# A change to a kernel

A Trainium2 kernel in raw Bass. Each change is traced through the code before it is run; then its result is given, and at the end why.

## The inputs

From the reference program:

~~~python
D_MODEL = 1024
BATCH = 1
SEQ = 512
DEPTH = 1
DEC_BATCH = 8
DEC_SEQ = 4
PAST_LEN = 4096
PAGE_SIZE = 128
MLA_HEADS = 8
QK_NOPE_DIM = 64
QK_ROPE_DIM = 32
V_HEAD_DIM = 64
Q_LORA_RANK = 384
KV_LORA_RANK = 256
KV_CACHE_DIM = KV_LORA_RANK + QK_ROPE_DIM
ROPE_THETA = 10000.0
MLA_SCALE = (QK_NOPE_DIM + QK_ROPE_DIM) ** -0.5
Q_BLOCK = 128
LRU_WIDTH = D_MODEL // 2
LRU_BLOCKS = 8
LRU_BLOCK_DIM = LRU_WIDTH // LRU_BLOCKS
LRU_C = 8.0
CONV_WIDTH = 4
MIX_OUT = MLA_HEADS * V_HEAD_DIM + LRU_WIDTH
IN_PROJ_DIM = Q_LORA_RANK + KV_LORA_RANK + QK_ROPE_DIM + 2 * LRU_WIDTH
IN_SPLITS = (Q_LORA_RANK, Q_LORA_RANK + KV_LORA_RANK, Q_LORA_RANK + KV_LORA_RANK + QK_ROPE_DIM,
             Q_LORA_RANK + KV_LORA_RANK + QK_ROPE_DIM + LRU_WIDTH)
N_MEM = 256
MEM_HEADS = 4
MEM_HEAD_DIM = D_MODEL // MEM_HEADS
D_FF = 4 * D_MODEL
EPS = 1e-6
F32 = jnp.float32
kernel_name = "hybrid_mla_rglru_memory_decode_step"
~~~

The reference program's inputs, by name, type and shape:

~~~text
x_prompt: float32 [1, 512, 1024]
x_sample: float32 [8, 4, 1024]
cache_mla: float32 [1, 320, 128, 288]
cache_mem_k: float32 [1, 8, 256, 4, 256]
cache_mem_v: float32 [1, 8, 256, 4, 256]
state_lru_h: float32 [1, 8, 512]
state_conv: float32 [1, 8, 3, 512]
page_table: int32 [8, 32]
mem_prompt: float32 [1, 256, 1024]
norm_mix_g: float32 [1, 1024]
w_in: float32 [1, 1024, 1696]
q_norm_g: float32 [1, 384]
w_q_up: float32 [1, 384, 768]
kv_norm_g: float32 [1, 256]
w_uk: float32 [1, 256, 8, 64]
w_uv: float32 [1, 256, 8, 64]
conv_w: float32 [1, 4, 512]
conv_b: float32 [1, 512]
lru_w_a: float32 [1, 8, 64, 64]
lru_b_a: float32 [1, 512]
lru_w_x: float32 [1, 8, 64, 64]
lru_b_x: float32 [1, 512]
lru_lambda: float32 [1, 512]
w_out: float32 [1, 1024, 1024]
norm_mem_g: float32 [1, 1024]
mem_norm_g: float32 [1, 1024]
w_mem_q: float32 [1, 1024, 1024]
w_mem_k: float32 [1, 1024, 1024]
w_mem_v: float32 [1, 1024, 1024]
w_mem_o: float32 [1, 1024, 1024]
norm_mlp_g: float32 [1, 1024]
w_up: float32 [1, 1024, 4096]
w_down: float32 [1, 4096, 1024]
final_norm_g: float32 [1024]
~~~

## The kernel

This version passes the check below. Parts that the changes do not touch are left out, as marked.

~~~python
import concourse.bass as bass
from concourse import mybir
from contextlib import ExitStack
F32 = mybir.dt.float32
F32R = mybir.dt.float32r
I32 = mybir.dt.int32
U32 = mybir.dt.uint32
ALU = mybir.AluOpType
ACT = mybir.ActivationFunctionType
AX = mybir.AxisListType.X
D, TP, BD, TD = 1024, 512, 8, 4
TS = BD * TD
T = TP + TS
HALF = T // 2
KD = D // 128
# ... lines 16 to 42 left out
T_OUT, T_MQ, T_MO, T_MLP = 44, 52, 60, 68
# ... lines 44 to 50 left out
BANK_OF = (0, 2, 3, 0, 1, 3, 2)
# ... lines 52 to 63 left out
def build(nc, x_prompt, x_sample, cache_mla, cache_mem_k, cache_mem_v, state_lru_h, state_conv, page_table,
# ... lines 65 to 71 left out
    with ctx:
# ... lines 73 to 76 left out
        def at(name, shape, dt, offset):
            return nc.alloc_sbuf_tensor_at(name, shape, dt, offset=offset)
# ... lines 79 to 102 left out
        act_hi = keep("act_hi", [128, KD, T], F32R)
        act_lo = keep("act_lo", [128, KD, T], F32R)
# ... lines 105 to 123 left out
        M0 = P0 + 36864
# ... lines 125 to 172 left out
        nmn = at("nmn", [128, 2], F32, M0 + 37344)
        pTs = at("pTs", [128, 512], F32, M0 + 37440)
        qrc = at("qrc", [128, BD * 32], F32, M0 + 50112)
        ctxn = at("ctxn", [128, 512], F32, M0 + 41792)
        qlat = at("qlat", [128, 2, BD, 32], F32, M0 + 43968)
        qropez = at("qropez", [128, BD, 128], F32, M0 + 46016)
        ps = [at("ps0", [128, 512], F32, M0 + 50112), at("ps1", [128, 512], F32, R0)]
        pick = at("pick", [128, 32], F32, M0 + 52160)
        wuv = at("wuv", [128, 2, 512], F32, COS0)
        ctxh = at("ctxh", [128, NH, CR], F32, Q0)
        pnT = at("pnT", [32, 256], F32, Q0 + 16384)
        ml = at("ml", [32, 2, 9, BD], F32, M0 + 18432)
        wt = at("wt", [32, 9, BD], F32, M0 + 19072)
        mx = at("mx", [32, BD], F32, M0 + 19456)
        wq = at("wq", [128, 18], F32, M0 + 19520)
        wd = at("wd", [128, 16, 32], F32, M0 + 19648)
        fin = at("fin", [128, 2, CR], F32, M0 + 21760)
        ctxa = at("ctxa", [128, 2, BD, 32], F32, M0 + 23808)
        mp = at("mp", [128, 2, M], F32, M0)
        mpT = at("mpT", [128, 2, 2, 512], F32, M0 + 2048)
        kcT = at("kcT", [128, 8, 4, 128], F32, M0)
        kv = [at(f"kv{i}", [128, 2, D], F32, o) for i, o in enumerate(
            [P0 + 8192 * i for i in range(4)] + [M0 + 16384 + 8192 * i for i in range(3)])]
        kv7 = [at(f"kv7{m}", [128, D], F32, o) for m, o in enumerate((P0 + 32768, R0))]
        zq = at("zq", [128, 8, 288], F32, M0 + 40960)
        sps = at("sps", [128, 256], F32, M0 + 50176)
        sctx = at("sctx", [128, 256], F32, M0 + 51200)
        msm = at("msm", [128, 3, 16], F32, M0 + 52224)
        sst = at("sst", [128, 4], F32, M0 + 52416)
        qm = at("qm", [128, KD, T], F32, Q0)
# ... lines 203 to 209 stand in the diff
        b12 = at("b12", [128, 4, HALF], F32, M0 + 43520)
        r1 = at("r1", [128, 4, HALF], F32, M0 + 47872)
        pw_hi = at("pw_hi", [128, 7, 512], F32R, S0)
        pw_lo = at("pw_lo", [128, 7, 512], F32R, S0 + 14336)
        rx_lo = at("rx_lo", [128, 4, 3 * HALF], F32R, S0 + 28672)
        rx = at("rx", [128, 3 * HALF], F32, S0 + 41728)
        praw = [at(f"praw{z}", [128, 2, 2, 512], F32, o) for z, o in enumerate((Q0, S0 + 44992))]
        rx_hi = at("rx_hi", [128, 4, 3 * HALF], F32R, Q0 + 8192)
        yn = at("yn", [128, 5, D], F32, P0)
        gps = ctx.enter_context(nc.psum_tensor("gps", [128, 4, 512], F32))
        aux = ctx.enter_context(nc.psum_tensor("aux", [128, 4, 512], F32))
        ident_in, const_in, vec_in, side_in = sem("ident_in"), sem("const_in"), sem("vec_in"), sem("side_in")
        x_in = [sem(f"x_in{i}") for i in range(5)]
        mem_in = sem("mem_in")
        raw_in = [sem(f"raw_in{i}") for i in range(2)]
        raw_rest = [sem(f"raw_rest{i}") for i in range(2)]
        w_ready, pool_step, w_half, w_hi = sem("w_ready"), sem("pool_step"), sem("w_half"), sem("w_hi")
        tile_done = sem("tile_done")
        tile_free = [sem("tile_free0"), sem("tile_free1")]
        dve_step, act_step = sem("dve_step"), sem("act_step")
        pool_set = sem("pool_set")
        side_T, vec_ok = sem("side_T"), sem("vec_ok")
        xt_T, xt_a, xt_d = sem("xt_T"), sem("xt_a"), sem("xt_d")
        nm_sqa, nm_sum, nm_used, nm_var, nm_rs, nm_t, nm_hi, nm_lo = (
            sem(f"nm_{s}") for s in ("sqa", "sum", "used", "var", "rs", "t", "hi", "lo"))
        nx_hi, nx_lo, nx_sq, nx_acc, nx_ps, nx_var, nx_rt = (
            sem(f"nx_{s}") for s in ("hi", "lo", "sq", "acc", "ps", "var", "rt"))
        mn_a, mn_d, mn_hi, mn_lo = (sem(f"mn_{s}") for s in ("a", "d", "hi", "lo"))
        kr_ok = sem("kr_ok")
        mem_half, mem_T, mem_ev, mem_out = sem("mem_half"), sem("mem_T"), sem("mem_ev"), [sem("mem_out0"), sem("mem_out1")]
        xc_ok, lg_ps, lg_e, lg_r, lg_a, lg_v, lg_s, lg_u = (
            sem(f"lru_{s}") for s in ("conv", "gates", "exp", "sig", "a", "v", "sqrt", "u"))
        gl_sq, gl_z, gl_e, gl_t, gl_hi, gl_lo = (sem(f"gelu_{s}") for s in ("sq", "z", "e", "t", "hi", "lo"))
        tail_ok, tail_ev = sem("tail_ok"), sem("tail_ev")
        sp_a, sp_d = sem("softplus_act"), sem("softplus_dve")
        q_raw, q_swap, q_rope, q_ok = sem("q_raw"), sem("q_swap"), sem("q_rope"), sem("q_ok")
        row_T, row_ev, row_out = sem("row_T"), sem("row_ev"), [sem("row_out0"), sem("row_out1")]
        v_ok, k_rope, k_ok = sem("v_ok"), sem("k_rope"), sem("k_ok")
        at_s, at_nm, at_exp, at_p, at_T, at_pT, at_pv, at_hi, at_lo = (
            sem(f"at_{s}") for s in ("s", "nm", "exp", "p", "T", "pT", "pv", "hi", "lo"))
        wk_T, wk_ev, ql_ps, ql_ok = sem("wk_T"), sem("wk_ev"), sem("ql_ps"), sem("ql_ok")
        page_in = [sem(f"page_in{r}") for r in range(4)]
        g_rope = sem("g_rope")
        idx_ok = sem("idx_ok")
        new_pe, new_dve, new_act = sem("new_pe"), sem("new_dve"), sem("new_act")
        g_T, g_ta, g_td, g_S, g_max, g_exp, g_PT, g_pe, g_V, g_cb = (
            sem(f"g_{s}") for s in ("T", "ta", "td", "S", "max", "exp", "PT", "pe", "V", "cb"))
        fold_pe, fold_dve, fold_act = sem("fold_pe"), sem("fold_dve"), sem("fold_act")
        kv_in = [sem(f"kv_in{i}") for i in range(8)]
        ks_zero, ks_q, ks_T, ks_ea, ks_ed, ks_S, ks_max, ks_exp, ks_p, ks_pT, ks_z, ks_pv, ks_o, ks_hi, ks_lo = (
            sem(f"ks_{s}") for s in ("zero", "q", "T", "ea", "ed", "S", "max", "exp", "p", "pT", "z", "pv", "o",
                                     "hi", "lo"))
        res_ok = sem("res_ok")
        mlp_r, mlp_sq, mlp_hi, mlp_lo = sem("mlp_relu"), sem("mlp_sq"), sem("mlp_hi"), sem("mlp_lo")
        mlp_mix = sem("mlp_mix")
        pair_sum, pair_lo_d, pair_ps, pair_ev, pair_cp = (sem(f"pair_{z}") for z in ("sum", "lo_d", "ps", "ev", "cp"))
        pair_raw, pair_hi, pair_lo_p = raw_rest, w_hi, w_half
        y_T, y_a, y_d, y_out = sem("y_T"), sem("y_a"), sem("y_d"), sem("y_out")
        block = ctx.enter_context(nc.Block())
        def cols(name, i=0):
            o = VEC[name][0] + i
            return vec[:, o:o + 1]
# ... lines 272 to 277 stand in the diff
                    5: raw[:, 1, 1, :], 6: raw[:, 0, 1, :]}[i]
        def low_ready(q, i):
# ... lines 280 to 287 stand in the diff
            return where[:, n, :]
        def steps(ap):
            return ap.rearrange("p (b t) -> p b t", t=TD)
        kp = lambda w: w.rearrange("(k p) n -> p k n", p=128)
        win_v, wmk_v, wmv_v = kp(w_in[0]), kp(w_mem_k[0]), kp(w_mem_v[0])
        wqu_v = w_q_up[0].rearrange("(k p) (h e) -> p k h e", p=128, e=DN + DR)
        wuk_v = w_uk[0].rearrange("(k p) h d -> p k (h d)", p=128)
        wuv_v = w_uv[0].rearrange("(k p) h d -> p k (h d)", p=128)
        wout_v, wmq_v, wmo_v, wup_v = kp(w_out[0]), kp(w_mem_q[0]), kp(w_mem_o[0]), kp(w_up[0])
        wdn_v = w_down[0].rearrange("(g k p) n -> g p k n", p=128, k=KD)
        by_pairs = lambda c: c.rearrange("(p m) h d -> p m (h d)", m=2)
        def kv_of(slot, m):
            return kv[slot][:, m, :] if slot < 7 else kv7[m][:, :]
        rows_of_pages = cache_mla[0].rearrange("a (e k) n -> (a e) (k n)", e=8)
        @block.sync
        def _(sp):
            sp.dma_start(ident[:, :], t_ident).then_inc(ident_in, 16)
            for i in range(4):
                sp.dma_start(xs[:, i, :], x_prompt[0, 128 * i:128 * i + 128, :]).then_inc(x_in[i], 16)
            sp.dma_start(xs[0:TS, 4, :], x_sample.rearrange("b t n -> (b t) n")).then_inc(x_in[4], 16)
            def load_unit(u, src, n):
                if u >= 2:
                    sp.wait_ge(w_ready, u - 1)
                k = src.shape[1]
                sp.dma_start(wraw[:, u % 2, 0:n].rearrange("p (k n) -> p k n", k=k), src).then_inc(raw_in[u % 2], 16)
            for i in range(2):
                load_unit(i, win_v[:, :, IN_COLS[i]:IN_COLS[i] + 128], 1024)
            sp.wait_ge(pool_set, 2)
            for m, w in enumerate((lru_w_a, lru_w_x)):
                pairs = w[0].rearrange("(a two) d e -> two d a e", two=2)
# ... lines 318 to 450 left out
        def _(pool):
# ... lines 452 to 454 left out
            def split(slot, n, k, first_raw, used):
# ... lines 456 to 461 left out
                nc.gpsimd.tensor_tensor(wlo[:, slot, 0:n], wraw[:, slot, 0:n], whi[:, slot, 0:n].bitcast(F32),
                                        ALU.subtract).then_inc(w_ready, 1)
            def split_first():
                pool.wait_ge(raw_in[0], 16)
                for z in range(2):
# ... lines 467 to 470 left out
                    nc.gpsimd.tensor_tensor(wlo[:, 0, part], wraw[:, 0, part], whi[:, 0, part].bitcast(F32),
                                            ALU.subtract).then_inc((w_half, w_ready)[z], 1)
            def split_rest(u):
                slot = u % 2
                pool.wait_ge(raw_in[slot], 16 * (u // 2 + 1))
                for z in range(2):
                    part = slice(512 * z, 512 * z + 512)
                    pool.wait_ge(w_hi, 2 * (u - U_MK) + z + 1)
                    ins = nc.gpsimd.tensor_tensor(wlo[:, slot, part], wraw[:, slot, part],
                                                  whi[:, slot, part].bitcast(F32), ALU.subtract)
# ... lines 481 to 485 left out
            def pair_low(q, i):
                pool.wait_ge(pair_hi, HI_0 + 7 * q + i + 1)
                nc.gpsimd.tensor_tensor(pw_lo[:, i, :], block_of(q, i), pw_hi[:, i, :].bitcast(F32), ALU.subtract
                                        ).then_inc(pair_lo_p, 1)
            for u in range(U_MLP + 8 * GROUPS):
# ... lines 491 to 515 left out
                if u == 2:
                    pool.wait_ge(ident_in, 32)
                    pool.wait_ge(nx_var, 3)
# ... lines 519 to 535 left out
        def _(pe):
            def free_tile(t):
                if t >= 2:
                    pe.wait_ge(tile_free[t % 2], t // 2)
# ... lines 540 to 548 left out
            T_PARTS = (slice(0, HALF), slice(HALF, T))
            def weights(slot, n, w, k, lo, width):
                return (whi, wlo)[w][:, slot, k * n + lo:k * n + lo + width]
            def act_tile(u, t, first=None, src=(act_hi, act_lo)):
# ... lines 553 to 557 left out
                product(lambda a: gps[:, 2 * (t % 2) + a, 0:HALF], KD,
                        lambda w, k: weights(u % 2, 128, w, k, 0, 128),
                        lambda x, k, part: src[x][:, k, part], T_PARTS, first).then_inc(tile_done, 1)
            def norm_sum(j, sq, banks):
                pe.wait_ge(nm_sum, j + 1)
                for a in range(2):
                    mm = nc.tensor.matmul(aux[:, banks[a], 0:HALF], ones[:, :], sq[:, a * HALF:(a + 1) * HALF],
# ... lines 565 to 579 left out
            def all_sum(j):
                pe.wait_ge(nx_acc, 7 * j)
                for a in range(2):
                    mm = nc.tensor.matmul(aux[:, a, 0:HALF], ones[:, :], acc[:, a * HALF:(a + 1) * HALF],
# ... lines 584 to 619 left out
            for i in range(14):
# ... lines 621 to 623 left out
                if i == 1:
                    pe.wait_ge(vec_ok, 2)
                    pe.wait_ge(nx_var, 4)
# ... lines 627 to 639 left out
            def key_rope_swap():
                pe.wait_ge(const_in, 16 * 22)
                pe.wait_ge(nm_var, 2)
                pe.wait_ge(tile_free[0], 4)
                for a in range(2):
                    mm = nc.tensor.matmul(aux[64:96, a, 0:HALF], swap[64:96, :], kr[64:96, a * HALF:(a + 1) * HALF],
# ... lines 646 to 661 left out
            def value_tile(n):
                u, p = U_MK + n, (n - 8) // 2
                pe.wait_ge(w_half, n + 2)
                if n % 2 == 0:
                    pe.wait_ge(tile_free[p % 2], T_MV // 2 + 2 * (p // 2))
# ... lines 667 to 679 left out
            def mem_turn(n):
                pe.wait_ge(tile_free[n % 2], (T_MK + n) // 2 + 1)
# ... lines 682 to 698 left out
            def q_swap_(a):
# ... lines 700 to 702 left out
                for z in range(2):
                    for j in range(4):
                        r = slice(32 * j, 32 * j + 32)
                        mm = nc.tensor.matmul(aux[r, z, 0:HALF], swap[r, :], qr[r, a, z * HALF:(z + 1) * HALF],
# ... lines 707 to 721 left out
            for i in range(6):
# ... lines 723 to 725 left out
                product(lambda a: gps[:, 2 * (t % 2) + a, 0:HALF], 3,
# ... lines 727 to 759 left out
            def absorb():
                pe.wait_ge(wk_ev, 4)
                pe.wait_ge(tile_free[1], (T_UK + 3) // 2 + 1)
# ... lines 763 to 791 left out
            for n in range(4 * H + 5):
# ... lines 793 to 822 left out
                if m >= 0 and m % 2:
# ... lines 824 to 827 left out
                    if m == 9:
                        pe.wait_ge(tile_free[0], (T_UK + 2) // 2 + 1)
# ... lines 830 to 918 left out
            def out_part(i, a, ks):
                for k in ks:
                    for s, (w, x) in enumerate(((0, 0), (1, 0), (0, 1))):
                        mm = nc.tensor.matmul(gps[:, 2 * i + a, 0:HALF], weights(i, 128, w, k, 0, 128),
                                              (act_hi, act_lo)[x][:, k, T_PARTS[a]],
# ... lines 924 to 929 left out
            pe.wait_ge(tile_free[0], T_OUT // 2)
            pe.wait_ge(tile_free[1], T_OUT // 2)
# ... lines 932 to 986 left out
            def key_turn(n):
# ... lines 988 to 992 left out
                elif n % 2 == 0:
                    pe.wait_ge(tile_free[n // 2], T_MO // 2)
# ... lines 995 to 1053 left out
                        pe.wait_ge(at_pT, A_N + m - 1)
                    for mt in range(2):
                        mm = nc.tensor.transpose(aux[:, 2 + m % 2, 128 * mt:128 * mt + 128],
                                                 mp[:, m % 2, 128 * mt:128 * mt + 128], ident[:, :])
                    mm.then_inc(at_T, 1)
                if n == 4 * MH + 2:
                    pe.wait_ge(ks_o, 1)
                    pe.wait_ge(at_exp, A_N + 4 * MH)
                    for dd in range(2):
                        mm = nc.tensor.transpose(aux[:, 1, 128 * dd:128 * dd + 128], sctx[:, 128 * dd:128 * dd + 128],
                                                 ident[:, :])
                    mm.then_inc(ks_pT, 1)
                m = n - 3
                if m >= 0 and m % 4 == 3:
                    h = m // 4
                    pe.wait_ge(at_pT, A_N + m + 1)
                    for dd in range(2):
                        o = 2 * h + dd
                        if o >= 4:
                            pe.wait_ge(at_lo, 4 + o - 3)
                        for mt in range(2):
                            mm = nc.tensor.matmul(gps[:, o % 4, :], memV[:, mt, 128 * o:128 * o + 128],
                                                  mpT[:, h % 2, mt, :], start=(mt == 0), stop=(mt == 1))
                        mm.then_inc(at_pv, 1)
            pe.wait_ge(ks_lo, 1)
            for i in range(8):
                act_tile(U_MO + i, T_MO + i, (lambda k: pe.wait_ge(at_lo, 4 + k + 1)) if i == 0 else None)
            def moving(i, k, lo):
                x, r = (act_hi, act_lo)[lo], (rx_hi, rx_lo)[lo]
                return {0: x[:, k, low], 1: x[:, k, high], 2: r[:, k, HALF:2 * HALF], 3: x[:, 4 + k, low],
# ... lines 1084 to 1090 stand in the diff
                        pe.wait_ge(*low_ready(q, i))
                        if i == 3:
                            pe.wait_ge(pair_cp, q + 1)
                        if i == 5:
                            pe.wait_ge(pair_ev, 7 * q + 2)
                        if i == 6:
                            pe.wait_ge(pair_ev, 7 * q + 1)
                    if p == 0:
                        if i < 2:
                            pe.wait_ge(mlp_lo, 16 * g + 2 * k + i + 1)
                        else:
                            pe.wait_ge(mlp_lo, 16 * g + 8 + 2 * k + (1 if i in (3, 6) else 2))
                    for n, (w, x) in enumerate(((0, 0), (1, 0), (0, 1))):
                        mm = nc.tensor.matmul(out, (pw_hi, pw_lo)[w][:, i, 128 * k:128 * k + 128], moving(i, k, x),
                                              start=(first_use and k == 0 and n == 0), stop=(k == 3 and n == 2),
                                              skip_group_check=True)
                if 3 in ks:
                    mm.then_inc(pair_ps, 1)
            def down_pair(q):
# ... lines 1110 to 1123 stand in the diff
                for i in (2, 3, 4):
                    pair_part(q, i, range(3, 4))
                pair_part(q, 5, range(4))
                pair_part(q, 6, range(4))
# ... lines 1128 to 1135 stand in the diff
                        all_sum(2)
                for p in range(PAIRS):
                    down_pair(4 * g + p)
            def y_turn(i, z):
                n = 128 if i < 4 else TS
                if (i, z) == (3, 1):
                    pe.wait_ge(y_a, 1)
                elif (i, z) == (4, 0):
                    pe.wait_ge(y_a, 2)
                elif (i, z) == (4, 1):
                    pe.wait_ge(y_d, 1)
                for k in range(4):
                    pe.wait_ge(nx_hi, 24 + 4 * z + k + 1)
                    mm = nc.tensor.transpose(y_bank(i, z)[0:n, 128 * k:128 * k + 128],
                                             XG[:, 4 * z + k, 128 * i:128 * i + n], ident[:, :])
                mm.then_inc(y_T, 1)
            pe.wait_ge(nx_var, 6)
            pe.wait_ge(pair_ev, 7 * 15 + 5)
            for i, z in Y_ORDER[:3]:
                y_turn(i, z)
            pe.wait_ge(nx_acc, 20)
            for i in range(5):
                n = 128 if i < 4 else TS
                nc.tensor.matmul(aux[0:n, 3, i:i + 1], acc[:, 128 * i:128 * i + n], ones[:, 0:1],
                                 start=(i == 0), stop=True, skip_group_check=True)
            pe.wait_ge(nx_sq, 5 + 8 * 3)
            for i in range(5):
                n = 128 if i < 4 else TS
                mm = nc.tensor.matmul(aux[0:n, 3, i:i + 1], sqb[1][:, (KD - 1) % 2, 128 * i:128 * i + n], ones[:, 0:1],
                                      start=False, stop=True, skip_group_check=True)
            mm.then_inc(nx_ps, 1)
            pe.wait_ge(pair_ev, 7 * 16)
# ... lines 1168 to 1170 left out
        def _(act):
            count = [0]
            def step(ins):
                count[0] += 1
                ins.then_inc(act_step, 1)
                act.wait_ge(act_step, count[0])
# ... lines 1177 to 1188 left out
            def row_square(i, n):
                act.wait_ge(nx_var, 1)
                if i:
                    act.wait_ge(nx_sq, i)
                nc.scalar.activation(junk[0:n, :], xs[0:n, i, :], ACT.Square, accum_out=rsx[0:n, i:i + 1]
                                     ).then_inc(nx_sq, 1)
            for i in range(5):
                n = 128 if i < 4 else TS
                act.wait_ge(xt_T, 2 * i + 1)
                nc.scalar.copy(XT[:, 0:4, 128 * i:128 * i + n],
# ... lines 1199 to 1203 left out
            def square_of(j, k):
# ... lines 1205 to 1208 left out
                nc.scalar.activation(acc[:, :] if k == 0 else sqb[j > 1][:, k % 2, :], XT[:, k, :], ACT.Square
# ... lines 1210 to 1212 left out
            for k in range(KD):
                if k == 4:
                    act.wait_ge(xt_d, 5)
                raw_hi(act_hi[:, k, :], k, "norm_mix_g")
            for i in range(2, 5):
                row_square(i, 128 if i < 4 else TS)
            act.wait_ge(nx_var, 2)
            nc.scalar.activation(rsx[:, 0:5], rsx[:, 0:5], ACT.Sqrt).then_inc(nx_rt, 1)
            def norm_square(n, src, t):
                act.wait_ge(tile_free[t % 2], t // 2 + 1)
                nc.scalar.activation(sq_qc[:, n, :], src, ACT.Square).then_inc(nm_sqa, 1)
# ... lines 1224 to 1226 left out
            def norm_hi(j, t_of, hi_of, kt):
                for k in range(kt):
                    act.wait_ge(nm_t, NORM_BASE[j] + k + 1)
                    nc.scalar.copy(hi_of(k), t_of(k)).then_inc(nm_hi, 1)
            act.wait_ge(mem_in, 32)
            for m in range(2):
                nc.scalar.activation(mjunk[:, :], xs[:, m, :], ACT.Square, accum_out=nba[:, m:m + 1]).then_inc(mn_a, 1)
# ... lines 1234 to 1248 left out
            def weight_hi(n, z):
# ... lines 1250 to 1259 left out
                nc.scalar.copy(whi[:, u % 2, part], wraw[:, u % 2, part]).then_inc(w_hi, 1)
            def mem_copy(n):
                t = T_MK + n
                act.wait_ge(tile_done, t + 1)
                nc.scalar.copy(memKT[:, n, :], gps[:, 2 * (t % 2), 0:M]).then_inc(tile_free[t % 2], 1)
            def value_copy(p):
# ... lines 1266 to 1268 left out
                nc.scalar.copy(memV[:, :, 256 * p:256 * p + 256], gps[:, 2 * (p % 2):2 * (p % 2) + 2, 0:256]
                               ).then_inc(tile_free[p % 2], 2)
                if p == 3:
                    act.wait_ge(tile_free[0], T_QU // 2)
                    act.wait_ge(tile_free[1], T_QU // 2)
                    act.dma_start(mem_v_out[0, 0].rearrange("(m p) h d -> p m (h d)", p=128), memV[:, :, :]
                                  ).then_inc(y_out, 16)
            def mem_rows(n):
# ... lines 1277 to 1279 left out
                nc.scalar.copy(knat[:, n % 2, :, :], aux[:, 3, 0:M].rearrange("p (m n) -> p m n", m=2)
# ... lines 1281 to 1322 left out
            def gelu_square(w):
                nc.scalar.activation(lt[:, w, :], gate[:, w, :], ACT.Square).then_inc(gl_sq, 1)
# ... lines 1325 to 1327 left out
            def gelu_hi(w):
                act.wait_ge(gl_t, w + 1)
                nc.scalar.copy(act_hi[:, 4 + w, :], lt[:, w, :]).then_inc(gl_hi, 1)
# ... lines 1331 to 1335 left out
            for n in range(1, 17):
# ... lines 1337 to 1349 left out
                if n in (4, 5, 6):
                    if n == 4:
                        act.wait_ge(lg_v, NW)
                        act.wait_ge(tile_free[0], T_MK // 2)
                        act.wait_ge(tile_free[1], T_MK // 2)
# ... lines 1355 to 1366 left out
            nc.scalar.copy(tnat[:, :], aux[0:48, 2, :]).then_inc(tail_ev, 1)
            def row_copy(i):
# ... lines 1369 to 1376 left out
                nc.scalar.copy(dst, aux[0:n, 3, 0:ROW]).then_inc(row_ev, 1)
# ... lines 1378 to 1382 left out
            for i in range(6):
                t = T_QU + i
                act.wait_ge(tile_done, t + 1)
                if i < 2:
                    step(nc.scalar.activation(halves(qr[:, i, :]), gps[:, 2 * (t % 2):2 * (t % 2) + 2, 0:HALF],
                                              ACT.Copy, scale=MLA_SCALE))
                else:
                    for e in range(2):
                        step(nc.scalar.activation(halves(q[0:64, 2 * (i - 2) + e, :]),
                                                  gps[64 * e:64 * e + 64, 2 * (t % 2):2 * (t % 2) + 2, 0:HALF],
                                                  ACT.Copy, scale=MLA_SCALE))
                act.sem_inc(tile_free[t % 2], 1)
# ... lines 1395 to 1399 left out
            for i in range(4):
                t = T_UV + i
                act.wait_ge(tile_done, t + 1)
                step(nc.scalar.copy(vn[:, i, :], gps[:, 2 * (t % 2), :]))
                act.sem_inc(tile_free[t % 2], 1)
                act.sem_inc(v_ok, 1)
            def k_copy(j):
# ... lines 1407 to 1410 left out
                nc.scalar.copy(Kb[0:64, (2 * j) % 4, :], gps[0:64, 2 * (t % 2), :]).then_inc(k_ok, 1)
                nc.scalar.copy(Kb[0:64, (2 * j + 1) % 4, :], gps[64:128, 2 * (t % 2), :]).then_inc(k_ok, 1)
                act.wait_ge(k_ok, 2 * j + 2)
                act.sem_inc(tile_free[t % 2], 1)
# ... lines 1415 to 1417 left out
            for n in range(4 * H + 7):
# ... lines 1419 to 1428 left out
                if 0 <= m < 4 * H:
# ... lines 1430 to 1433 left out
                    nc.scalar.copy(pT[:, m % 2, 0:i + 1, 128 * i:128 * i + 128],
# ... lines 1435 to 1437 left out
                if m >= 0 and m % 8 == 7:
                    j = m // 8
                    act.wait_ge(at_pv, 4 * j + 4)
                    nc.scalar.copy(act_hi[:, j, 0:TP], gps[:, 3 - 3 * (j % 2), :]).then_inc(at_hi, 1)
# ... lines 1442 to 1446 left out
            def turned(n):
                for k in range(8 * n, 8 * n + 8, 2):
                    act.wait_ge(g_T, k + 1)
                    i = k % 8
                    nc.scalar.copy(cT[:, i // 4, 512 * (i % 4):512 * (i % 4) + 512], gps[:, (k + 1) % 4, :]).then_inc(g_ta, 1)
            def keep_ctx(n):
                act.wait_ge(g_V, n + 1)
                nc.scalar.copy(ctxh[:, n, :], aux[:, 3, 0:256]).then_inc(g_cb, 1)
# ... lines 1455 to 1471 left out
            nc.scalar.copy(act_hi[:, 0:4, TP:T], aux[:, 3, 0:4 * TS].rearrange("p (k n) -> p k n", k=4)
                           ).then_inc(fold_act, 1)
            def raw_norm(j, gain):
# ... lines 1475 to 1478 left out
                act.wait_ge(nx_var, 4 + j)
# ... lines 1480 to 1482 left out
            for n in range(0, BD * MH, 2):
# ... lines 1484 to 1486 left out
                nc.scalar.copy(kcT[:, n % 8, :, :], gps[:, n % 4, :].rearrange("p (a n) -> p a n", a=4)
# ... lines 1488 to 1491 left out
            for n in range(4 * MH + 3):
# ... lines 1493 to 1499 left out
                if 0 <= m < 4 * MH:
                    h, i = divmod(m, 4)
                    act.wait_ge(at_T, A_N + m + 1)
                    if i == 0 and h >= 2:
                        act.wait_ge(at_pv, 2 * H + 2 * (h - 1))
                    nc.scalar.copy(mpT[:, h % 2, :, 128 * i:128 * i + 128],
                                   aux[:, 2 + m % 2, 0:M].rearrange("p (k n) -> p k n", n=128)).then_inc(at_pT, 1)
                if n == 4 * MH + 2:
                    act.wait_ge(ks_pT, 2)
                    nc.scalar.copy(act_hi[:, :, TP:T].rearrange("p (h e) n -> p e h n", e=2),
                                   aux[:, 1, 0:256].rearrange("p (e h n) -> p e h n", e=2, h=MH)).then_inc(ks_hi, 1)
                m = n - 3
                if m >= 0 and m % 4 == 3:
                    for o in (2 * (m // 4), 2 * (m // 4) + 1):
                        act.wait_ge(at_pv, 2 * H + o + 1)
                        nc.scalar.copy(act_hi[:, o, 0:TP], gps[:, o % 4, :]).then_inc(at_hi, 1)
                if n == 4 * MH:
                    act.wait_ge(ks_pv, 1)
                    nc.scalar.copy(sctx[:, :], aux[:, 0, 0:MD]).then_inc(ks_o, 1)
            raw_norm(2, "norm_mlp_g")
            def pair_high(q, i):
                if i in (1, 2, 4, 6):
                    act.wait_ge(pair_sum, 4 * q + {1: 1, 2: 2, 4: 3, 6: 4}[i])
                else:
                    act.wait_ge(pair_raw[q % 2], REST_0 + 32 * (q // 2 + 1))
                if q:
                    act.wait_ge(pair_ps, 7 * (q - 1) + i + 1)
                nc.scalar.copy(pw_hi[:, i, :], block_of(q, i)).then_inc(pair_hi, 1)
            def pair_copy(q):
# ... lines 1529 to 1551 stand in the diff
                if j < 4:
                    nc.scalar.copy(act_hi[:, j, high], r1[:, j, :]).then_inc(mlp_hi, 1)
                else:
                    nc.scalar.copy(rx_hi[:, j - 4, :], rx[:, :]).then_inc(mlp_hi, 1)
            def final_high(k):
                act.wait_ge(res_ok, 16 + k + 1)
                if k < KD - 1:
                    raw_hi(XG[:, k, :], k, "final_norm_g")
                square_of(3, k)
                if k == KD - 1:
                    raw_hi(XG[:, k, :], k, "final_norm_g")
            HIGH_AFTER = {0: (0, 1, 2, 3), 2: (4, 5, 6)}
            for g in range(GROUPS):
                for j in range(8):
                    up_high(8 * g + j)
                    if j == 7:
                        pair_copy(4 * g)
                    mix_high(8 * g + j)
                    for i in HIGH_AFTER[j] if j in HIGH_AFTER else ():
                        pair_high(4 * g, i)
                for p in range(PAIRS):
                    pair = 4 * g + p
                    if p:
                        pair_copy(pair)
                    if p < PAIRS - 1:
                        for i in (0, 1, 2):
                            pair_high(pair + 1, i)
                    if g == GROUPS - 1 and p:
                        final_high(2 * p - 2)
                        final_high(2 * p - 1)
# ... lines 1582 to 1586 left out
            act.wait_ge(nx_var, 7)
            nc.scalar.activation(rsx[:, 0:5], rsx[:, 0:5], ACT.Sqrt).then_inc(nx_rt, 1)
            act.wait_ge(nx_var, 8)
# ... lines 1590 to 1599 left out
        def _(dve):
            count = [0]
            loop = [0]
            def step(ins):
                count[0] += 1
                ins.then_inc(dve_step, 1)
                dve.wait_ge(dve_step, loop[0] + count[0])
            V = nc.vector
            V.memset(rsx[:, :], 1.0).then_inc(nx_var, 1)
# ... lines 1609 to 1619 left out
            def raw_lo(lo, hi, k, gain, n):
                dve.wait_ge(nx_hi, n)
                V.scalar_tensor_tensor(out=lo, in0=XT[:, k, :], scalar=cols(gain, k), in1=hi.bitcast(F32),
                                       op0=ALU.mult, op1=ALU.subtract).then_inc(nx_lo, 1)
            def norm_var(j, rs, dim, banks):
                dve.wait_ge(nm_used, j + 1)
                step(V.tensor_scalar(halves(rs), aux[:, banks[0]:banks[1] + 1, 0:HALF], 1.0 / dim, EPS,
# ... lines 1627 to 1629 left out
            for k in range(KD):
                raw_lo(act_lo[:, k, :], act_hi[:, k, :], k, "norm_mix_g", k + 1)
                if k == 5:
                    dve.wait_ge(nx_sq, 5)
                    V.tensor_scalar(rsx[:, 0:5], rsx[:, 0:5], 1.0 / D, EPS, ALU.mult, ALU.add).then_inc(nx_var, 1)
                if k == 6:
                    dve.wait_ge(nx_rt, 1)
                    V.reciprocal(rsx[:, 0:5], rsx[:, 0:5]).then_inc(nx_var, 1)
            dve.wait_ge(nx_var, 3)
# ... lines 1639 to 1648 left out
            V.tensor_copy(rs0[:, TP:T], aux[:, 3, 0:TS]).then_inc(nx_var, 1)
            dve.wait_ge(nx_var, 4)
# ... lines 1651 to 1658 left out
            def scaled(t, dst):
                dve.wait_ge(tile_done, t + 1)
                V.tensor_tensor(halves(dst), gps[:, 2 * (t % 2):2 * (t % 2) + 2, 0:HALF], halves(rs0[:, :]), ALU.mult
                                ).then_inc(tile_free[t % 2], 1)
            def lru_in(w):
# ... lines 1664 to 1666 left out
                step(V.tensor_tensor(lx[:, w, 3:3 + HALF], gps[:, p, 0:HALF], rs0[:, 0:HALF], ALU.mult))
                step(V.tensor_tensor(lx[:, w, 3 + HALF:3 + TP], gps[:, p + 1, 0:TP - HALF], rs0[:, HALF:TP], ALU.mult))
                V.tensor_tensor(lxs[:, w, :, 3:7], steps(gps[:, p + 1, TP - HALF:HALF]), steps(rs0[:, TP:T]), ALU.mult
                                ).then_inc(tile_free[t % 2], 1)
            def conv(w):
                n = TP + 56
                cw = lambda j: vec[:, VEC["conv_w"][0] + NW * j + w:VEC["conv_w"][0] + NW * j + w + 1]
                dve.wait_ge(tile_free[(I_LX + w) % 2], (I_LX + w) // 2 + 1)
# ... lines 1675 to 1709 left out
            for k in range(KD):
                dve.wait_ge(mn_hi, KD)
                V.scalar_tensor_tensor(out=mT_lo[:, k, :], in0=aux[:, k // 2, (k % 2) * 256:(k % 2) * 256 + 256],
                                       scalar=cols("mem_norm_g", k), in1=mT_hi[:, k, :].bitcast(F32),
                                       op0=ALU.mult, op1=ALU.subtract).then_inc(mn_lo, 1)
# ... lines 1715 to 1725 left out
            V.tensor_tensor(halves(kr[64:96, :]), gps[64:96, 0:2, 0:HALF], halves(rs0[64:96, :]), ALU.mult
                            ).then_inc(tile_free[0], 1)
# ... lines 1728 to 1761 left out
            def norm_lo(j, t_of, hi_of, lo_of, kt):
                for k in range(kt):
                    dve.wait_ge(nm_hi, NORM_BASE[j] + k + 1)
                    V.tensor_tensor(lo_of(k), t_of(k), hi_of(k).bitcast(F32), ALU.subtract).then_inc(nm_lo, 1)
# ... lines 1766 to 1770 left out
            step(V.tensor_tensor(halves(lt[R, 3, :]), aux[R, 0:2, 0:HALF], halves(sinT[R, :]), ALU.mult))
# ... lines 1772 to 1802 left out
            for w in range(NW):
                dve.wait_ge(gl_hi, w + 1)
                V.tensor_tensor(act_lo[:, 4 + w, :], lt[:, w, :], act_hi[:, 4 + w, :].bitcast(F32), ALU.subtract
                                ).then_inc(gl_lo, 1)
            for a in range(2):
                dve.wait_ge(q_swap, a + 1)
                V.tensor_tensor(halves(ntq[:, :]), aux[:, 0:2, 0:HALF], halves(sinT[:, :]), ALU.mult).then_inc(q_rope, 1)
# ... lines 1810 to 1857 left out
            for n in range(4 * H + 8):
# ... lines 1859 to 1877 left out
                if m >= 0 and m % 8 == 7:
                    j = m // 8
                    dve.wait_ge(at_hi, j + 1)
                    V.tensor_tensor(act_lo[:, j, 0:TP], gps[:, 3 - 3 * (j % 2), :], act_hi[:, j, 0:TP].bitcast(F32),
                                    ALU.subtract).then_inc(at_lo, 1)
# ... lines 1883 to 1915 left out
            V.tensor_tensor(wt[:, :, :], ml[:, 0, :, :], mx[:, :].unsqueeze(1).to_broadcast([32, 9, BD]), ALU.subtract
# ... lines 1917 to 1934 left out
            V.tensor_tensor(act_lo[:, 0:4, TP:T], aux[:, 3, 0:4 * TS].rearrange("p (k n) -> p k n", k=4),
                            act_hi[:, 0:4, TP:T].bitcast(F32), ALU.subtract).then_inc(fold_dve, 1)
            def residual(t, k):
                dve.wait_ge(tile_done, t + 1)
                x = halves(XT[:, k, :])
                step(V.tensor_tensor(x, gps[:, 2 * (t % 2):2 * (t % 2) + 2, 0:HALF], x, ALU.add))
                dve.sem_inc(tile_free[t % 2], 1)
# ... lines 1942 to 1947 left out
            def raw_norm(j, t0, gain):
# ... lines 1949 to 1954 left out
                step(V.tensor_scalar(halves(rsn[:, :]), aux[:, 0:2, 0:HALF], 1.0 / D, EPS, ALU.mult, ALU.add))
                V.reciprocal(rsn[:, :], rsn[:, :]).then_inc(nx_var, 1)
                dve.wait_ge(nx_rt, j + 1)
            raw_norm(1, T_OUT, "norm_mem_g")
            for i in range(8):
                t = T_MQ + i
                dve.wait_ge(tile_done, t + 1)
                step(V.tensor_tensor(halves(qm[:, i, :]), gps[:, 2 * (t % 2):2 * (t % 2) + 2, 0:HALF],
                                     halves(rsn[:, :]), ALU.mult))
                dve.sem_inc(tile_free[t % 2], 1)
# ... lines 1965 to 1984 left out
            for n in range(4 * MH + 3):
# ... lines 1986 to 1997 left out
                if n == 4 * MH + 2:
                    dve.wait_ge(ks_hi, 1)
                    V.tensor_tensor(act_lo[:, :, TP:T].rearrange("p (h e) n -> p e h n", e=2),
                                    aux[:, 1, 0:256].rearrange("p (e h n) -> p e h n", e=2, h=MH),
                                    act_hi[:, :, TP:T].bitcast(F32).rearrange("p (h e) n -> p e h n", e=2), ALU.subtract
                                    ).then_inc(ks_lo, 1)
                m = n - 3
                if m >= 0 and m % 4 == 3:
                    for o in (2 * (m // 4), 2 * (m // 4) + 1):
                        dve.wait_ge(at_hi, 4 + o + 1)
                        V.tensor_tensor(act_lo[:, o, 0:TP], gps[:, o % 4, :], act_hi[:, o, 0:TP].bitcast(F32),
                                        ALU.subtract).then_inc(at_lo, 1)
            raw_norm(2, T_MO, "norm_mlp_g")
            def pair_sums(q, n):
                raw = praw[q % 2]
                if n == 0:
                    dve.wait_ge(pair_raw[q % 2], REST_0 + 32 * (q // 2 + 1))
                    if q:
                        dve.wait_ge(pair_lo_d, 3 * q)
                    V.tensor_tensor(s_sum[:, :], raw[:, 1, 0, :], raw[:, 1, 1, :], ALU.add).then_inc(pair_sum, 1)
                elif n == 1:
                    dve.wait_ge(pair_sum, 4 * q + 1)
                    V.tensor_tensor(raw[:, 1, 0, :], raw[:, 0, 0, :], raw[:, 1, 0, :], ALU.add).then_inc(pair_sum, 1)
                elif n == 2:
                    dve.wait_ge(pair_sum, 4 * q + 2)
                    dve.wait_ge(pair_lo_p, HALF_0 + 4 * q + 1)
                    V.tensor_tensor(raw[:, 0, 0, :], s_sum[:, :], raw[:, 0, 0, :], ALU.add).then_inc(pair_sum, 1)
                else:
                    dve.wait_ge(pair_sum, 4 * q + 3)
                    dve.wait_ge(pair_lo_p, HALF_0 + 4 * q + 3)
                    V.tensor_tensor(raw[:, 0, 1, :], raw[:, 0, 0, :], raw[:, 0, 1, :], ALU.add).then_inc(pair_sum, 1)
            def pair_low(q, i):
                dve.wait_ge(pair_hi, HI_0 + 7 * q + i + 1)
                V.tensor_tensor(pw_lo[:, i, :], block_of(q, i), pw_hi[:, i, :].bitcast(F32), ALU.subtract
                                ).then_inc(pair_lo_d, 1)
            def up_tile(n):
                j, t = n % 8, T_MLP + n
                dve.wait_ge(tile_done, t + 1)
                if n >= 2:
                    dve.wait_ge(mlp_sq, n - 1)
                V.scalar_tensor_tensor(out=halves(mr[:, n % 2, :]), in0=gps[:, 2 * (t % 2):2 * (t % 2) + 2, 0:HALF],
                                       scalar=0.0, in1=halves(rsn[:, :]), op0=ALU.max, op1=ALU.mult
# ... lines 2040 to 2069 stand in the diff
                a, b, c, d = (out[:, z, 0:HALF] for z in range(4))
                if p:
                    pair_low(q, 6)
                dve.wait_ge(pair_ps, 7 * q + 2)
                V.tensor_tensor(x22, x22, c, ALU.subtract).then_inc(pair_ev, 1)
                if ahead:
                    pair_sums(q + 1, 0)
                    pair_sums(q + 1, 1)
                dve.wait_ge(pair_ps, 7 * q + 3)
                dve.wait_ge(pair_ev, 7 * q + 1)
                V.tensor_tensor(x22, d, x22, ALU.add).then_inc(pair_ev, 1)
                if ahead:
                    pair_low(q + 1, 1)
                dve.wait_ge(pair_ps, 7 * q + 4)
                V.tensor_tensor(x11, a, x11, ALU.add).then_inc(pair_ev, 1)
                if last and p:
                    gather_square(3, 2 * p - 2)
                    gather_square(3, 2 * p - 1)
                if ahead:
                    pair_sums(q + 1, 2)
                dve.wait_ge(pair_ps, 7 * q + 5)
                dve.wait_ge(pair_cp, q + 1)
                V.tensor_tensor(b, b, p1s[q % 2][:, :], ALU.add).then_inc(pair_ev, 1)
                dve.wait_ge(pair_ev, 7 * q + 4)
                V.tensor_tensor(x22, x22, b, ALU.subtract)
                V.tensor_tensor(x21, x21, b, ALU.subtract)
                V.tensor_tensor(x12, b, x12, ALU.add).then_inc(pair_ev, 1)
                if ahead:
                    pair_sums(q + 1, 3)
                dve.wait_ge(pair_ps, 7 * q + 6)
                dve.wait_ge(pair_ev, 7 * q + 5)
                V.tensor_tensor(x21, d, x21, ALU.add).then_inc(pair_ev, 1)
                if last:
                    dve.wait_ge(pair_ev, 7 * q + 6)
# ... lines 2104 to 2107 left out
                V.tensor_tensor(x12, c, x12, ALU.add).then_inc(pair_ev, 1)
                if last:
                    dve.wait_ge(pair_ev, 7 * q + 7)
# ... lines 2111 to 2130 left out
            V.tensor_scalar(rsx[0:TS, 4:5], aux[0:TS, 3, 4:5], 1.0 / D, EPS, ALU.mult, ALU.add).then_inc(nx_var, 1)
            dve.wait_ge(nx_rt, 4)
            V.reciprocal(rsx[:, 0:5], rsx[:, 0:5]).then_inc(nx_var, 1)
            dve.wait_ge(nx_var, 8)
# ... lines 2135 to 2179 left out
~~~

## The check

Each version is built for the chip and then run in the instruction-level simulator with its race detector on. The run must end, and the outputs must be finite and agree with the reference within bounds. A version can fail by a data race, a semaphore race, a deadlock, NaN or inf, wrong values, a read of memory that it has not written, or a refusal by the build. The simulator fills memory that was never written with NaN and refuses most reads of bytes that still belong to an earlier tile. The race detector takes semaphore waits and drains, with what follows from them, as order. Queue order serves between TensorE's matmuls and transposes, except in the row-tile case below; on another engine it does not order a compute instruction's write after an earlier compute instruction's read, whatever the distance. It also counts as data races, when nothing orders them, two engines on one PSUM bank and 32-partition quadrant, reads included; two matmuls from different row tiles of one tiling mode into one bank and quadrant; and two Pool instructions in which different Q7 cores both read or both write the same 16 partitions, the cores being counted from each operand's start partition. A wait on an engine's compute instruction covers its earlier compute instructions. Most reads of SBUF or PSUM bytes last written under another tensor's name are refused, padding included.

## Change 1, to the kernel above

~~~diff
--- before.py
+++ after.py
@@ -203,7 +203,6 @@
         h2_hi = at("h2_hi", [128, KD, T], F32R, M0)
         h2_lo = at("h2_lo", [128, KD, T], F32R, M0 + 17408)
         mr = at("mr", [128, 2, T], F32, M0 + 34816)
-        ms = at("ms", [128, T], F32, M0 + 39168)
         XG = at("XG", [128, KD, T], F32, M0)
         p1s = [at(f"p1s{z}", [128, HALF], F32, M0 + 34816 + 2176 * z) for z in range(2)]
         s_sum = at("s_sum", [128, 512], F32, M0 + 41344)
@@ -272,6 +271,8 @@
         def halves(t):
             return t.rearrange("p (a n) -> p a n", a=2)
         low, high = slice(0, HALF), slice(HALF, T)
+        def squared(n):
+            return aux[:, 2 * (n % 2):2 * (n % 2) + 2, 0:HALF]
         def block_of(q, i):
             raw = praw[q % 2]
             return {0: raw[:, 0, 0, :], 1: s_sum[:, :], 2: raw[:, 1, 0, :], 3: raw[:, 0, 1, :], 4: raw[:, 0, 0, :],
@@ -280,8 +281,8 @@
             if i in POOL_LOW:
                 return pair_lo_p, HALF_0 + 4 * q + POOL_LOW.index(i) + 1
             return pair_lo_d, 3 * q + DVE_LOW.index(i) + 1
-        Y_BANKS = (((aux, 0), (aux, 1)), ((aux, 2), (gps, 2)), ((gps, 0), (gps, 3)), ((gps, 1), (aux, 0)),
-                   ((aux, 2), (aux, 1)))
+        Y_BANKS = (((aux, 0), (aux, 1)), ((gps, 2), (aux, 2)), ((gps, 0), (gps, 3)), ((gps, 1), (aux, 0)),
+                   ((gps, 2), (aux, 1)))
         Y_ORDER = [(0, 0), (1, 0), (2, 0), (3, 0), (0, 1), (1, 1), (2, 1), (3, 1), (4, 0), (4, 1)]
         def y_bank(i, z):
             where, n = Y_BANKS[i][z]
@@ -1084,7 +1085,7 @@
                         4: r[:, k, 0:HALF], 5: r[:, k, 2 * HALF:3 * HALF], 6: x[:, 4 + k, high]}[i]
             def pair_part(q, i, ks):
                 g, p = divmod(q, PAIRS)
-                out = (aux, gps)[p % 2][:, BANK_OF[i], 0:HALF]
+                out = (gps, aux)[p % 2][:, BANK_OF[i], 0:HALF]
                 first_use = i in (0, 1, 2, 4)
                 for k in ks:
                     if k == 0:
@@ -1110,14 +1111,16 @@
                 g, p = divmod(q, PAIRS)
                 if q >= 2:
                     pe.wait_ge(pair_ev, 7 * (q - 1))
+                if p == 0:
+                    pe.wait_ge(tile_free[0], (T_MLP + 8 * g + 8) // 2)
                 if p == 1:
-                    for z in range(2):
-                        pe.wait_ge(tile_free[z], (T_MLP + 8 * g + 8) // 2)
+                    pe.wait_ge(mlp_lo, 16 * g + 16)
                 if p:
                     for i in range(7):
                         pair_part(q, i, range(4))
                     return
                 pair_part(q, 0, range(4))
+                pe.wait_ge(tile_free[1], (T_MLP + 8 * g + 8) // 2)
                 pair_part(q, 1, range(4))
                 for i in (2, 3, 4):
                     pair_part(q, i, range(3))
@@ -1128,8 +1131,8 @@
             for g in range(GROUPS):
                 for j in range(8):
                     v = 8 * g + j
-                    if g and j < 2:
-                        pe.wait_ge(pair_ev, 7 * (4 * g - 1) + (5, 7)[j])
+                    if g and j == 0:
+                        pe.wait_ge(pair_ev, 7 * (4 * g - 1))
                     act_tile(U_MLP + v, T_MLP + v, (lambda k: pe.wait_ge(nx_lo, 16 + k + 1)) if v == 0 else None,
                              (h2_hi, h2_lo))
                     if v == 0:
@@ -1529,23 +1532,27 @@
                 act.wait_ge(pair_ps, 7 * q + 1)
                 if q >= 2:
                     act.wait_ge(pair_ev, 7 * (q - 1))
-                nc.scalar.copy(p1s[q % 2][:, :], (aux, gps)[q % 2][:, 0, 0:HALF]).then_inc(pair_cp, 1)
+                nc.scalar.copy(p1s[q % 2][:, :], (gps, aux)[q % 2][:, 0, 0:HALF]).then_inc(pair_cp, 1)
             def up_high(n):
                 g, j = divmod(n, 8)
                 act.wait_ge(mlp_r, n + 1)
-                if n:
-                    act.wait_ge(mlp_lo, 2 * n)
+                if n == 0:
+                    act.wait_ge(nx_var, 6)
+                if n >= 2:
+                    act.wait_ge(mlp_lo, 2 * (n - 1))
                 if g and j == 0:
                     act.wait_ge(pair_ps, 28 * g)
+                if g and j < 2:
+                    act.wait_ge(pair_ev, 28 * g)
                 if j < 4:
-                    nc.scalar.activation(ms[:, low], mr[:, n % 2, low], ACT.Square)
+                    nc.scalar.activation(squared(n)[:, 0, :], mr[:, n % 2, low], ACT.Square)
                     nc.scalar.activation(b12[:, j, :], mr[:, n % 2, high], ACT.Square).then_inc(mlp_sq, 1)
                     act.wait_ge(mlp_sq, n + 1)
-                    nc.scalar.copy(act_hi[:, j, low], ms[:, low]).then_inc(mlp_hi, 1)
+                    nc.scalar.copy(act_hi[:, j, low], squared(n)[:, 0, :]).then_inc(mlp_hi, 1)
                 else:
-                    nc.scalar.activation(ms[:, :], mr[:, n % 2, :], ACT.Square).then_inc(mlp_sq, 1)
+                    nc.scalar.activation(squared(n), halves(mr[:, n % 2, :]), ACT.Square).then_inc(mlp_sq, 1)
                     act.wait_ge(mlp_sq, n + 1)
-                    nc.scalar.copy(act_hi[:, j, :], ms[:, :]).then_inc(mlp_hi, 1)
+                    nc.scalar.copy(halves(act_hi[:, j, :]), squared(n)).then_inc(mlp_hi, 1)
             def mix_high(n):
                 j = n % 8
                 act.wait_ge(mlp_mix, n + 1)
@@ -2040,30 +2047,29 @@
                                        ).then_inc(mlp_r, 1)
                 dve.wait_ge(mlp_r, n + 1)
                 dve.sem_inc(tile_free[t % 2], 1)
-                dve.wait_ge(mlp_sq, n + 1)
+                dve.wait_ge(mlp_hi, 2 * n + 1)
+                x = squared(n)
                 if j < 4:
-                    V.tensor_tensor(r1[:, j, :], ms[:, low], b12[:, j, :], ALU.subtract).then_inc(mlp_mix, 1)
+                    V.tensor_tensor(r1[:, j, :], x[:, 0, :], b12[:, j, :], ALU.subtract).then_inc(mlp_mix, 1)
                     dve.wait_ge(mlp_mix, n + 1)
-                    dve.wait_ge(mlp_hi, 2 * n + 1)
-                    V.tensor_tensor(act_lo[:, j, low], ms[:, low], act_hi[:, j, low].bitcast(F32), ALU.subtract
+                    V.tensor_tensor(act_lo[:, j, low], x[:, 0, :], act_hi[:, j, low].bitcast(F32), ALU.subtract
                                     ).then_inc(mlp_lo, 1)
                     dve.wait_ge(mlp_hi, 2 * n + 2)
                     V.tensor_tensor(act_lo[:, j, high], r1[:, j, :], act_hi[:, j, high].bitcast(F32), ALU.subtract
                                     ).then_inc(mlp_lo, 1)
                 else:
-                    V.tensor_tensor(rx[:, HALF:2 * HALF], b12[:, j - 4, :], ms[:, high], ALU.subtract)
-                    step(V.scalar_tensor_tensor(out=rx[:, 0:HALF], in0=r1[:, j - 4, :], scalar=-1.0, in1=ms[:, high],
+                    V.tensor_tensor(rx[:, HALF:2 * HALF], b12[:, j - 4, :], x[:, 1, :], ALU.subtract)
+                    step(V.scalar_tensor_tensor(out=rx[:, 0:HALF], in0=r1[:, j - 4, :], scalar=-1.0, in1=x[:, 1, :],
                                                 op0=ALU.mult, op1=ALU.subtract))
-                    V.tensor_tensor(rx[:, 2 * HALF:3 * HALF], ms[:, low], rx[:, 0:HALF], ALU.add).then_inc(mlp_mix, 1)
-                    dve.wait_ge(mlp_hi, 2 * n + 1)
-                    V.tensor_tensor(act_lo[:, j, :], ms[:, :], act_hi[:, j, :].bitcast(F32), ALU.subtract
+                    V.tensor_tensor(rx[:, 2 * HALF:3 * HALF], x[:, 0, :], rx[:, 0:HALF], ALU.add).then_inc(mlp_mix, 1)
+                    V.tensor_tensor(halves(act_lo[:, j, :]), x, halves(act_hi[:, j, :].bitcast(F32)), ALU.subtract
                                     ).then_inc(mlp_lo, 1)
                     dve.wait_ge(mlp_hi, 2 * n + 2)
                     V.tensor_tensor(rx_lo[:, j - 4, :], rx[:, :], rx_hi[:, j - 4, :].bitcast(F32), ALU.subtract
                                     ).then_inc(mlp_lo, 1)
             def down_pair(q):
                 g, p = divmod(q, PAIRS)
-                out = (aux, gps)[p % 2]
+                out = (gps, aux)[p % 2]
                 last, ahead = g == GROUPS - 1, p < PAIRS - 1
                 x21, x22 = XT[:, 2 * p, low], XT[:, 2 * p, high]
                 x11, x12 = XT[:, 2 * p + 1, low], XT[:, 2 * p + 1, high]
~~~

### Trace

1. The hunks in order.
- H1 removes the SBUF tensor `ms`.
- H2 adds `squared(n)`, which is `aux` banks 0-1 for even n and 2-3 for odd n, columns 0:272.
- H3 swaps entries of `Y_BANKS`: (1,0) becomes gps2, (1,1) becomes aux2, (4,0) becomes gps2.
- H4 sends even pairs to `gps` and odd pairs to `aux` in `pair_part`.
- H5 adds `tile_free[0]` and `tile_free[1]` waits for p == 0 and `mlp_lo >= 16g+16` for p == 1 in PE `down_pair`.
- H6 makes the PE up tiles wait `pair_ev >= 7(4g-1)` at j == 0.
- H7 changes ACT: the source of `pair_copy`, new waits in `up_high`, and squares written to `squared(n)`.
- H8 changes DVE: `up_tile` waits `mlp_hi >= 2n+1` and reads `squared(n)`, and `down_pair` swaps its banks.

2. Legality of the operands. ACT writes fp32 into PSUM, a 4-byte dtype. Each DVE instruction has one PSUM input (`x`) and one SBUF input; the Trainium skill, "PSUM — Partial Sum Buffer", allows at most one tensor input from PSUM. `halves(act_hi[:, j, :])` has shape [128,2,272], equal to `squared(n)`. The add `b, b, p1s` still has one PSUM input. No printed line still names `ms`.

3. ACT against DVE on `squared(n)`. `mlp_hi` rises twice per n: 2n+1 from the copy in `up_high`, 2n+2 from `mix_high`. `mlp_lo` rises twice per n on DVE.
- DVE reads `squared(n)` only after `mlp_hi >= 2n+1`, which is ACT's last access to those banks for that n.
- `mix_high(n)` reads `r1` or `rx` in SBUF and touches no bank.
- ACT overwrites the same banks at n+2 after `mlp_lo >= 2(n+1)`, the last DVE increment of n. For n=2 the wait is 2, for n=9 it is 16 (n=7 ends at 16), for n=31 it is 60 (n=29 ends at 60).
- Neighbouring n use different banks, so no collision arises between n and n+1.

4. The wait on `mlp_lo` went from 2n to 2(n-1). Did the stronger wait guard anything else? ACT runs `mix_high(n-1)` before `up_high(n)`, and it waits `mlp_mix >= n`.
- `b12[:, j]` is read by DVE at j and j+4. At n=11 (j=3) the wait is 20, which covers n=7.
- `rx`: DVE rewrites it at n+1 after its own wait `mlp_hi >= 2n+2`, unchanged. Its own read for `rx_lo` at n precedes the rewrite on the same engine. The rewrite follows `mlp_hi >= 2n+3`, and `up_high(n+1)` formerly waited `mlp_lo >= 2n+2`, which was the order for that read. Now `up_high(n+1)` waits only `mlp_lo >= 2n`.
- Another cover exists: `up_tile(n+1)` issues the relu after the `rx_lo` instruction and then runs `dve.wait_ge(mlp_r, n + 1)` on it. A wait on an engine's compute instruction covers its earlier compute instructions, so the read of `rx` is finished before the rewrite.
- `act_hi[:, j]` was read by the previous group's pairs, closed by `pair_ps >= 28g`.

5. First use of `aux` by ACT at n=0 and n=1. PE runs `all_sum(2)` after up tile 0, writing aux 0-1, and DVE `raw_norm(2)` reads them in a `step` before the reciprocal raises `nx_var`.
- Count of `nx_var`: memset 1, scale 2, reciprocal 3, `rs0` copy 4, `raw_norm(1)` 5, `raw_norm(2)` 6. The wait for 6 is the right value.
- `mlp_r >= 1` also follows it, since DVE runs `raw_norm(2)` before `up_tile(0)`.
- Banks 2-3 were last read by ACT's `mpT` copies. PE waited on `at_pT` for those, and `tile_done` leads to `mlp_r`, which orders the n=1 write behind them.

6. Later groups. The pair with p=3 (q=4g-1) now lies in `aux`. ACT waits `pair_ev >= 28g` for j<2. Pair 4g-1 ends at 7(4g-1)+7 = 28g; for g=1 that is 28. ACT's own `pair_copy(4g-1)` read is covered through `pair_cp`, which DVE waits on before event 7q+4. Can this wait block for ever? DVE's `down_pair(4g-1)` needs `pair_cp` and `pair_hi` of that pair, all issued earlier on ACT, so it completes.

7. PE up tiles into `gps`. The last `gps` pair is q=4g-2, ending at 7(4g-2)+7 = 7(4g-1), the new wait; for g=1 it is 21. Tile j=1 follows tile j=0 on PE, behind the same wait. `pair_copy(4g-2)` is covered through event 7q+4.

8. Pair p=0 into `gps`. T_MLP=68; for g=0 the wait value is 38. Tile 74 (j=6, banks 0-1) raises `tile_free[0]` to 74//2+1 = 38, and tile 75 (banks 2-3) raises `tile_free[1]` to 38.
- Part 0 writes bank `BANK_OF[0]`=0 after `tile_free[0]`. Part 1 writes bank 2 after the new `tile_free[1]` wait. Bank 3 (part 2) and bank 1 (part 4) come later.
- The increments follow DVE's wait on `mlp_r`, so the relu read is complete.
- ACT's `pair_copy(4g)` sits after `up_high(7)` and before `mix_high(7)`, and waits `pair_ps >= 7q+1`. Part 0 needs `mlp_lo` up to 16g+7, `tile_free[0]` from tile 6, and the low weights of block 0, whose `pair_high` came after j=0. None depends on `mix_high(7)`, so no cycle forms.
- It reads gps bank 0 while DVE's relu for tile 7 uses banks 2-3. Part 3 rewrites bank 0 only after `pair_cp >= q+1`.

9. Pair p=1 into `aux`. `mlp_lo >= 16g+16` is DVE's last increment of j=7. It covers DVE's reads and, through `mlp_hi`, ACT's accesses.
- ACT wrote these banks, and accumulation flags matter. Each bank's first part (0, 1, 2, 4) has `start`, which clears the bank's written-bits; parts 3, 5, 6 accumulate into banks 0, 3, 2 onto PE's own sums.
- Pair p=3 waits `pair_ev >= 7(q-1)`, the end of q-2 in the same banks.

10. Tail. Pair 14 is in `gps` and ends at 105; pair 15 is in `aux`. PE waits `pair_ev >= 110`.
- The first turns write aux0, gps2 and gps0. In pair 15, aux0 is `a`, last read at event 7q+3 = 108. Both `gps` banks are free since 105.
- The sum matmuls write aux bank 3 (`d` of pair 15) after `nx_acc >= 20`. DVE's last read of `d` is event 7q+6 = 111. Is bank 3 free? The increments of `nx_acc` and their position relative to event 111 are in lines left out.
- The printed waits bear on it: the second matmul set waits `nx_sq >= 29`, a square of the last `XT` row, which needs `x12` of pair 15. The first set has `nx_acc >= 20` and the `nx_hi` waits for k=0..3, which come from pairs 12 and 13.
- With seven gathers per norm implied by `7 * j`, 20 = 14+6 is the gather of k=6. Row 6 is `XT[:, 2p]` of pair 15, finished by `x21` at event 111. The line `dve.wait_ge(pair_ev, 7 * q + 6)` under `last` precedes that row's release. So the gather of k=6 follows event 111, which is also the last read of `d`.
- The remaining turns follow `pair_ev >= 112`. Reused banks: (3,1) aux0 waits `y_a >= 1`, (4,0) gps2 waits `y_a >= 2`, (4,1) aux1 waits `y_d >= 1`. The swap keeps (4,0) on the bank of (1,0), so these counts hold. (1,1) alone uses aux2.

11. Weighing. No printed line shows an unordered access, a cycle or an illegal operand. The riskiest new access is the sum matmul into aux bank 3 against DVE's read of `d` in pair 15. It is closed by `pe.wait_ge(nx_acc, 20)`, on a count inferred from the printed constants. Next comes ACT's overwrite of `squared(n)`, closed by `act.wait_ge(mlp_lo, 2 * (n - 1))` and `act.wait_ge(pair_ev, 28 * g)`. The version is expected to pass.

Verdict before the run: it passes the check (chance of passing: 82 in 100).

### Result

The version passed the check. It also gave the right result on a Trainium2 chip.

## Why change 1 passed

A near version failed with a data race:

~~~text
PsumBankConflict: PSUM bank conflict (core 0): Activation READ(aux) and the earlier DVE READ(aux) both use PSUM bank 4, partitions 0-31, and nothing orders them: the earlier instruction is DVE instruction #623 and engine Activation is only synchronized with DVE instructions through #622.
Prior Instruction I-12928 : DVE TensorTensor wait:S[mlp_sq]>=1 out=[dt.float32@r1_178_set:[[1088, 128], [1, 272]]] in=[dt.float32@aux_set:[[2048, 128], [1, 272]], dt.float32@b12_177_set:[[1088, 128], [1, 272]]] op=AluOpType.subtract  update:S[mlp_mix]++1
[cut]
~~~

From that version to this one:

~~~diff
--- before.py
+++ after.py
@@ -2048,10 +2048,9 @@
                 dve.wait_ge(mlp_r, n + 1)
                 dve.sem_inc(tile_free[t % 2], 1)
-                dve.wait_ge(mlp_sq, n + 1)
+                dve.wait_ge(mlp_hi, 2 * n + 1)
                 x = squared(n)
                 if j < 4:
                     V.tensor_tensor(r1[:, j, :], x[:, 0, :], b12[:, j, :], ALU.subtract).then_inc(mlp_mix, 1)
                     dve.wait_ge(mlp_mix, n + 1)
-                    dve.wait_ge(mlp_hi, 2 * n + 1)
                     V.tensor_tensor(act_lo[:, j, low], x[:, 0, :], act_hi[:, j, low].bitcast(F32), ALU.subtract
                                     ).then_inc(mlp_lo, 1)
@@ -2064,5 +2063,4 @@
                                                 op0=ALU.mult, op1=ALU.subtract))
                     V.tensor_tensor(rx[:, 2 * HALF:3 * HALF], x[:, 0, :], rx[:, 0:HALF], ALU.add).then_inc(mlp_mix, 1)
-                    dve.wait_ge(mlp_hi, 2 * n + 1)
                     V.tensor_tensor(halves(act_lo[:, j, :]), x, halves(act_hi[:, j, :].bitcast(F32)), ALU.subtract
                                     ).then_inc(mlp_lo, 1)
~~~

The change moves the squares from SBUF `ms` into PSUM `aux`, and both ScalarE and VectorE read them. The deciding rule is in the check and in the Trainium skill, "PSUM — Partial Sum Buffer": two engines on one bank and quadrant at once collide, even if both only read. The message agrees.

In `up_high`, `mlp_sq` rises after the Square. ScalarE then reads `squared(n)` again in the copy to `act_hi`, which raises `mlp_hi` to 2n+1. The near version released VectorE on `dve.wait_ge(mlp_sq, n + 1)`. The message shows this at n=0: I-12928 waits `mlp_sq>=1`, reads `aux` and `b12` and writes `r1`. The line of the Activation instruction is cut from the message; the only read of `aux` in `up_high` at n=0 is the copy to `act_hi[:, j, low]` from `squared(0)[:, 0, :]`. ScalarE had waited for VectorE only up to the relu, through `mlp_r`, so nothing ordered the two reads.

This version waits `dve.wait_ge(mlp_hi, 2 * n + 1)` before VectorE's first read, which is after ScalarE's last access to those banks for that n. The reverse order is `act.wait_ge(mlp_lo, 2 * (n - 1))`: at n=2 it asks for 2, the last increment of n=0.

The original kernel had the same `mlp_sq` wait. There `ms` lay in SBUF, where these two reads do not conflict. The near version on a chip: not run.

The trace in hindsight. Step 3 decided it: VectorE reads `squared(n)` only after `mlp_hi >= 2n+1`, a wait that the near version had only after VectorE's first reads of `squared(n)`. Step 11 ranked the sum matmul into `aux` bank 3 as riskiest and did not list this read-against-read case; the near version failed on it. Among the places that rested on left-out lines were step 10's reading of `nx_acc >= 20` as the gather of k=6 and its meaning of `y_a` and `y_d`, step 5's last reader of banks 2-3, and step 6's remaining `pair_high` calls. The pass shows those accesses ordered for the race detector and no deadlock; it does not confirm the inferred counts.

To carry over. When a buffer that ScalarE and VectorE both read moves from SBUF to PSUM, check that the second engine waits on the first engine's last read of that bank, not merely on its write.
